# A change to a kernel

A Trainium2 kernel in raw Bass. Each change is traced through the code before it is run; then its result is given, and at the end why.

## The inputs

From the reference program:

~~~python
D_MODEL = 1024
BATCH = 1
SEQ = 512
DEPTH = 2
N_META = 16
MLA_HEADS = 8
MLA_Q_RANK = 256
MLA_KV_RANK = 128
MLA_NOPE = 64
MLA_ROPE = 32
MLA_V = 64
ROPE_THETA = 10000.0
ATT_BLOCK = 128
DN_HEADS = 4
DN_DK = 128
DN_DV = 128
DN_CONV = 4
DN_CHUNK = 64
CV_CH = 512
CV_WIDTH = 31
D_FF = 2816
N_EXPERTS = 8
TOP_K = 2
D_FF_EXPERT = 1408
ALPHA = (2 * DEPTH) ** 0.25
BETA = (8 * DEPTH) ** -0.25
EPS = 1e-6
NEG_INF = -1e30
MLA_QK = MLA_NOPE + MLA_ROPE
DN_QKV = 2 * DN_HEADS * DN_DK + DN_HEADS * DN_DV
IN_SIZES = (MLA_Q_RANK, MLA_KV_RANK, MLA_ROPE, DN_QKV, DN_HEADS * DN_DV, DN_HEADS, DN_HEADS, CV_CH, CV_CH, D_MODEL, D_MODEL, D_MODEL)
IN_COLS = sum(IN_SIZES)
kernel_name = 'hybrid_gated_mla_deltanet_conformer_moe'
~~~

The reference program's inputs, by name, type and shape:

~~~text
x: float32 [1, 512, 1024]
meta_tokens: float32 [16, 1024]
w_in: float32 [2, 1024, 6568]
mla_q_norm: float32 [2, 256]
mla_w_uq: float32 [2, 256, 768]
mla_kv_norm: float32 [2, 128]
mla_w_ukv: float32 [2, 128, 1024]
dn_conv_w: float32 [2, 4, 1536]
dn_a_log: float32 [2, 4]
dn_dt_bias: float32 [2, 4]
dn_o_norm: float32 [2, 128]
cv_dw_w: float32 [2, 31, 512]
cv_dw_b: float32 [2, 512]
cv_ln_g: float32 [2, 512]
cv_ln_b: float32 [2, 512]
w_br_mla: float32 [2, 512, 1024]
w_br_dn: float32 [2, 512, 1024]
w_br_cv: float32 [2, 512, 1024]
w_mix_out: float32 [2, 1024, 1024]
ln1_g: float32 [2, 1024]
ln1_b: float32 [2, 1024]
ln2_g: float32 [2, 1024]
ln2_b: float32 [2, 1024]
ffn_w_gate: float32 [1, 1024, 2816]
ffn_w_up: float32 [1, 1024, 2816]
ffn_w_down: float32 [1, 2816, 1024]
moe_w_router: float32 [1, 1024, 8]
moe_w_gate: float32 [1, 8, 1024, 1408]
moe_w_up: float32 [1, 8, 1024, 1408]
moe_w_down: float32 [1, 8, 1408, 1024]
~~~

## The kernel

This version passes the check below. Parts that the changes do not touch are left out, as marked.

~~~python
from contextlib import ExitStack
import numpy as np
import concourse.bass as bass
import concourse.mybir as mybir
from concourse.alu_op_type import AluOpType as ALU
F32 = mybir.dt.float32
F32R = mybir.dt.float32r
U32 = mybir.dt.uint32
I32 = mybir.dt.int32
ACT = mybir.ActivationFunctionType
AX = mybir.AxisListType.X
P = 128
D = 1024
KD = D // P
N_META, SEQ = 16, 512
T = N_META + SEQ
HALF = T // 2
DEPTH = 2
HEADS, NOPE, ROPE, VD = 8, 64, 32, 64
# ... lines 20 to 25 left out
N_EXP = 8
F_TILES = 11
CAP = 192
CT = CAP // 2
ROUNDS = -(-SEQ // CAP)
TILES = [(0, N_META)] + [(N_META + P * i, P) for i in range(SEQ // P)]
NT = len(TILES)
WIN = [s for s, _ in TILES]
LEVELS = 7
# ... lines 35 to 40 stand in the diff
SEGMENTS = [("qkv", 12), ("ba", 1), ("z", 4), ("br0", 16), ("c", 4), ("uq", 8), ("kn", 4), ("v", NT),
            ("br1", 16), ("cv", 8), ("br2", 16), ("mix", 8)]
TILE0, _n = {}, 0
for _name, _k in SEGMENTS:
    TILE0[_name] = _n
    _n += _k
assert _n == MIX_TILES
LAST_TILE = ([TILE0["qkv"] + i for i in range(12)] + [TILE0["ba"]] + [TILE0["z"] + i for i in range(4)]
             + [TILE0["br0"] + 4 * i + j for i in range(4) for j in (0, 2, 3)]
# ... lines 50 to 70 left out
    def mark(self, name, label, n=1):
        self.raised[name] = self.raised.get(name, 0) + n
        if self.first:
            assert label not in self.notes, label
            self.notes[label] = (name, self.raised[name])
        return self.sems[name], n
    def at(self, label):
        if self.first and label not in self.notes:
            return next(iter(self.sems.values())), 1
        name, value = self.notes[label]
        return self.sems[name], value
def program(nc, counts, ins, out):
    mark, at = counts.mark, counts.at
    with ExitStack() as ctx:
        _program(nc, ctx, counts, mark, at, ins, out)
def _program(nc, ctx, counts, mark, at, ins, out):
    def sb(name, shape, dt=F32, where=None):
        return (where or ctx).enter_context(nc.sbuf_tensor(name, shape, dt))
# ... lines 89 to 92 left out
    h_hi = sb("h_hi", [P, KD, T], F32R)
    h_lo = sb("h_lo", [P, KD, T], F32R)
    raw = sb("raw", [P, RAW, DEEP])
    w_hi = sb("w_hi", [P, 2, DEEP], F32R)
    w_lo = sb("w_lo", [P, 2, DEEP], F32R)
# ... lines 98 to 116 left out
    ph = ExitStack()
# ... lines 118 to 143 left out
    ph = ExitStack()
# ... lines 145 to 153 left out
    stat = sb("stat", [P, 2, 4], where=ph)
    ph.close()
    ph = ExitStack()
    u_pad = sb("u_pad", [P, 4, CV_W - 1 + T], where=ph)
    cv_o = sb("cv_o", [P, 4, T], where=ph)
    m_hi = sb("m_hi", [P, KD, T], F32R, where=ph)
    m_lo = sb("m_lo", [P, KD, T], F32R, where=ph)
    ph.close()
    ph = ExitStack()
# ... lines 163 to 168 stand in the diff
    logits = sb("logits", [P, NT, N_EXP], where=ph)
    gates = sb("gates", [P, NT, N_EXP], where=ph)
    chosen = sb("chosen", [P, NT, N_EXP], where=ph)
    g_sel = sb("g_sel", [P, NT, N_EXP], where=ph)
    slots = sb("slots", [P, 4, N_EXP + 1], where=ph)
    top_v = sb("top_v", [P, NT, 8], where=ph)
    top_i = sb("top_i", [P, NT, 8], U32, where=ph)
    top_f = sb("top_f", [P, NT, 2], where=ph)
    top_w = sb("top_w", [P, NT, 2], where=ph)
# ... lines 178 to 181 left out
    xc = sb("xc", [P, KD, 2, CAP], F32R, where=ph)
    pick = sb("pick", [P, 2, 4, CAP], F32R, where=ph)
    put = sb("put", [CT, 2, SEQ], F32R, where=ph)
    moe_g = sb("moe_g", [P, 2, CAP], where=ph)
    moe_a = sb("moe_a", [P, 2, CAP], where=ph)
    ma_hi = sb("ma_hi", [P, F_TILES, CAP], F32R, where=ph)
    ma_lo = sb("ma_lo", [P, F_TILES, CAP], F32R, where=ph)
    y_f = sb("y_f", [P, 2, CAP], where=ph)
    gate_c = sb("gate_c", [CT, 2], where=ph)
# ... lines 191 to 196 stand in the diff
    def halves(ap):
        return ap.rearrange("p (h n) -> p h n", h=2)
    def work2(i):
        return psum[:, 4 + 2 * (i % 2):6 + 2 * (i % 2), 0:HALF]
    def bank4(b):
        return psum[:, b, :].rearrange("p (h n) -> p h n", h=4)
    def flat(b0, c0, n):
        return psum[:, b0:8, :].rearrange("p b n -> p (b n)")[:, c0:c0 + n]
    def vcol(name, i=0, rows=slice(0, P)):
# ... lines 206 to 213 left out
    raw_in = [sem(f"raw_in{j}") for j in range(RAW)]
# ... lines 215 to 217 left out
    hi_done = sem("hi_done")
    lo_done = [sem("lo_even"), sem("lo_odd")]
    tile_done = sem("tile_done")
# ... lines 221 to 226 left out
    silu_done = sem("silu_done")
    act_done = sem("act_done")
    acth_done = sem("acth_done")
    actl_done = sem("actl_done")
    y_done = sem("y_done")
# ... lines 232 to 250 left out
    EXP0 = [0, EXPERTS[0]]
    def panel0(l):
        return l * MIX_PANELS + EXP0[l] * PER_EXPERT
    def tile0(l):
        return l * MIX_TILES + EXP0[l] * PER_EXPERT
# ... lines 256 to 260 left out
    def _(sp):
        sp.dma_start(acc[:], ins["h0"]).then_inc(const_in, 16)
        for name, dst in (("ident", ident), ("cum_mask", cum_mask), ("neg_ji", neg_ji), ("neg_qk", neg_qk),
                          ("level_mask", level_mask), ("meta_rows", meta_rows), ("rope", rope),
                          ("expert_no", expert_no), ("router", router)):
            sp.dma_start(dst[:], ins[name]).then_inc(const_in, 16)
        sp.dma_start(vec[:], ins["vec"][0]).then_inc(vec_in, 16)
        def load(slot, src, cols, par, count):
            sp.wait_ge(lo_done[par], count)
            sp.dma_start(raw[:, slot, 0:cols], src).then_inc(raw_in[slot], 16)
        for l in range(DEPTH):
            g0 = panel0(l)
            if l == 0:
                for j in range(RAW):
                    sp.dma_start(raw[:, j, 0:WIDE], ins["mix_panels"][0, j]).then_inc(raw_in[j], 16)
            with nc.sync.Fori(0, MIX_PANELS // RAW - (l == 0)) as i:
                for j in range(RAW):
                    q = i * RAW + j + (RAW if l == 0 else 0)
                    src = ins["mix_panels"][l, bass.ds(q, 1)].rearrange("a p n -> p (a n)")
                    first = g0 + j - (RAW if l else 0)
                    load(j, src, WIDE, first % 2, i * (RAW // 2) + (first // 2 + 1))
            g0 += MIX_PANELS
            def expert_pair(i, before):
                for x in range(2):
                    for f in range(PER_EXPERT):
                        n = x * PER_EXPERT + f
                        e = i * 2 + (EXP0[l] + x)
                        name, j, cols = ("up_panels", f, WIDE) if f < 2 * F_TILES else \
                            ("down_panels", f - 2 * F_TILES, DEEP)
                        src = ins[name][e, j] if l == 0 else \
                            ins[name][bass.ds(e, 1), j].rearrange("a p n -> p (a n)")
                        load(n % RAW, src, cols, n % 2, before + ((g0 + n - RAW) // 2 + 1))
            if l == 0:
                expert_pair(0, 0)
            else:
                rounds = rounds_of(sp)
                with nc.sync.Fori(0, rounds) as r:
                    with nc.sync.Fori(0, N_EXP // 2) as i:
                        expert_pair(i, r * (N_EXP * PER_EXPERT // 2) + i * PER_EXPERT)
# ... lines 300 to 307 left out
    def _(pool):
        nc.gpsimd.memset(ones[:], 1.0).then_inc(*mark("set_up", "ones"))
        nc.gpsimd.memset(eps[:], EPS).then_inc(*mark("set_up", "eps"))
        for l in range(DEPTH):
            if l:
                pool.wait_ge(lo_done[1], panel0(l) // 2)
            for p in range(MIX_PANELS):
                g = panel0(l) + p
                slot, s = g % RAW, g % 2
                pool.wait_ge(raw_in[slot], 16 * (g // RAW + 1))
                if p >= 2:
                    pool.wait_ge(*at((l, "tile", LAST_TILE[p - 2])))
                elif l > 0:
                    pool.wait_ge(tile_done, tile0(l) - 1 + p)
                nc.gpsimd.tensor_copy(w_hi[:, s, 0:WIDE], raw[:, slot, 0:WIDE]).then_inc(hi_done, 1)
                pool.wait_ge(hi_done, g + 1)
                nc.gpsimd.tensor_tensor(w_lo[:, s, 0:WIDE], raw[:, slot, 0:WIDE],
                                        w_hi[:, s, 0:WIDE].bitcast(F32), ALU.subtract).then_inc(lo_done[s], 1)
            g0 = panel0(l) + MIX_PANELS
# ... lines 327 to 334 stand in the diff
            else:
                rounds = rounds_of(pool)
                with nc.gpsimd.Fori(0, rounds) as r:
                    with nc.gpsimd.Fori(0, N_EXP // 2) as i:
                        for n in range(0, 2 * PER_EXPERT, 2):
                            low(n, r * (N_EXP * PER_EXPERT) + i * (2 * PER_EXPERT))
    @block.tensor
    def _(pe):
        for s_ in (m_gather, m_scat, m_turn, m_yt):
# ... lines 344 to 347 left out
            for b in banks:
                for label in last_read.get(b, ()):
                    s, n = at(label)
                    waits[id(s)] = (s, max(n, waits.get(id(s), (s, 0))[1]))
                last_read[b] = readers
            for s, n in waits.values():
                pe.wait_ge(s, n)
        def mm3(dst, w_h, w_l, x_h, x_l, start, stop):
# ... lines 356 to 367 stand in the diff
            for hf in range(2):
                last = nc.tensor.matmul(dst[:, hf, :], ones[:], src[:, hf * HALF:(hf + 1) * HALF],
                                        start=start, stop=stop)
            return last
        def tile_of(l, name, i, b0, nb, x_h, x_l, panel):
            t = TILE0[name] + i
            g = panel0(l) + panel
# ... lines 375 to 381 stand in the diff
                pe.wait_ge(m_ylo, v * 4 + (2 * (m // 4) + 1))
                pe.wait_ge(m_put, v * 3 + 4)
            for ct in range(2):
                last = nc.tensor.transpose(psum[0:CT, 2 + ct, (m % 4) * P:(m % 4 + 1) * P],
                                           y_f[:, m % 2, ct * CT:(ct + 1) * CT], ident[:])
            last.then_inc(m_yt, 1)
        def branch(l, n, p0):
            for i in range(4):
                for m in (2 * i, 2 * i + 1):
                    for part in range(2):
                        if part == 0:
                            tile_of(l, f"br{n}", 2 * m, 0, KD, h_hi, h_lo, p0 + 3 * i + m % 2)
# ... lines 394 to 397 left out
        for l in range(DEPTH):
            pe.wait_ge(*at((l, "h")))
            for i in range(12):
                tile_of(l, "qkv", i, 0, KD, h_hi, h_lo, i)
            t = TILE0["ba"]
            bt = (tile0(l) + t) % 2
            pe.wait_ge(lo_done[0], panel0(l) // 2 + 7)
            take((2 * bt, 2 * bt + 1), (l, "evac", t))
            s = (panel0(l) + 12) % 2
            for c in range(NT):
                for k in range(KD):
                    last = mm3(psum[:, 2 * bt, 8 * c:8 * c + 8], h_hi[:, k, WIN[c]:WIN[c] + P],
                               h_lo[:, k, WIN[c]:WIN[c] + P], w_hi[:, s, 8 * k:8 * k + 8],
                               w_lo[:, s, 8 * k:8 * k + 8], k == 0, k == KD - 1)
            last.then_inc(*mark("tile_done", (l, "tile", t)))
# ... lines 413 to 416 left out
            def chunk_setup(c, b):
# ... lines 418 to 420 left out
                nc.tensor.matmul(psum[:, 4, 0:4], cum_mask[:], g_tok[:, c, :], start=True, stop=True)
                nc.tensor.matmul(psum[:, 4, 4:8], ones[:], g_tok[:, c, :], start=True, stop=True)\
# ... lines 423 to 475 left out
            def recur(c, b):
# ... lines 477 to 490 left out
                last.then_inc(*mark("pe_mix", (l, "up", c)))
# ... lines 492 to 523 left out
            for i in range(4):
                tile_of(l, "z", i, 0, KD, h_hi, h_lo, 13 + i)
            branch(l, 0, 17)
            for i in range(4):
                tile_of(l, "c", i, 0, KD, h_hi, h_lo, 29 + i)
# ... lines 529 to 541 left out
            s = (panel0(l) + 35) % 2
            for c in range(NT):
                t = TILE0["v"] + c
                bt = (tile0(l) + t) % 2
                take((2 * bt, 2 * bt + 1), (l, "evac", t))
                w = slice(WIN[c], WIN[c] + P)
                mm3(psum[:, 2 * bt, :], cn_hi[:, 2, w], cn_lo[:, 2, w], w_hi[:, s, 512:1024], w_lo[:, s, 512:1024],
                    True, True).then_inc(*mark("tile_done", (l, "tile", t)))
# ... lines 550 to 576 left out
            def values(n):
# ... lines 578 to 583 left out
                for j in range(i + 1):
                    kn = TILES[j][1]
                    last = nc.tensor.matmul(psum[r:r + VD, b, 0:qn], v_tok[0:kn, j, hd * VD:(hd + 1) * VD],
# ... lines 587 to 598 left out
            for i in range(8):
                tile_of(l, "cv", i, 0, KD, h_hi, h_lo, 48 + i)
# ... lines 601 to 627 left out
            if l == 1:
                take((4,), (l, "logits"))
                for c in range(NT):
                    for k in range(KD):
                        last = mm3(psum[:, 4, 8 * c:8 * c + 8], h_hi[:, k, WIN[c]:WIN[c] + P],
                                   h_lo[:, k, WIN[c]:WIN[c] + P], router_hi[:, k, :], router_lo[:, k, :],
                                   k == 0, k == KD - 1)
                last.then_inc(*mark("rt_pe", (l, "rt_pe")))
            g0 = panel0(l) + MIX_PANELS
# ... lines 637 to 658 stand in the diff
            pe.wait_ge(*at("chosen"))
            take((5,), "slots", "load")
            for c in range(1, NT):
                dst = psum[:, 5, 8 * (c - 1):8 * c]
                for b in range(1, c):
                    nc.tensor.matmul(dst, ones[:], chosen[:, b, :], start=(b == 1), stop=False)
                nc.tensor.matmul(dst, cum_mask[:], chosen[:, c, :], start=(c == 1), stop=True)
            for c in range(1, NT):
                last = nc.tensor.matmul(psum[:, 5, 32:40], ones[:], chosen[:, c, :], start=(c == 1), stop=(c == NT - 1))
            last.then_inc(*mark("rt_pe", "columns"))
            for n in range(8):
                c, hf = n // 2, n % 2
                take((n % 4,), ("tok_lo", n))
                for j in range(4):
                    last = nc.tensor.transpose(bank4(n % 4)[:, j, :], acc[:, 4 * hf + j, WIN[c + 1]:WIN[c + 1] + P],
                                               ident[:])
                last.then_inc(*mark("rt_pe", ("tok", n)))
            take(range(8))
            def gather(slot, v1):
                pe.wait_ge(m_pick, v1 + 2)
                for m in range(KD):
                    b = 6 + m % 2
                    pe.wait_ge(m_x, v1 * KD + max(m - 1, 1) if m < 2 else v1 * KD + m)
                    for part, src in ((0, tok_hi), (1, tok_lo)):
                        for c in range(4):
                            last = nc.tensor.matmul(psum[:, b, part * CAP:(part + 1) * CAP],
# ... lines 685 to 687 left out
            def scatter(v):
                pe.wait_ge(m_yhi, v * 4 + 1)
                pe.wait_ge(m_ylo, v * 4 + 1)
                for m in range(KD):
                    b = 4 + m % 2
                    pe.wait_ge(m_add, v * KD + max(m - 1, 1) if m < 2 else v * KD + m)
                    n = 0
                    for src in (yt_hi, yt_lo):
                        for c in range(2):
                            last = nc.tensor.matmul(psum[:, b, :], src[:, c, m * P:(m + 1) * P], put[:, c, :],
# ... lines 698 to 707 stand in the diff
            with nc.tensor.Fori(0, rounds) as r:
# ... lines 709 to 715 stand in the diff
                                if part == 0:
                                    pe.wait_ge(m_y, v * KD + 1)
# ... lines 718 to 725 stand in the diff
                            cc = slice(ct * CT, (ct + 1) * CT)
                            for c in range(4):
                                last = nc.tensor.transpose(psum[0:CT, 2 + ct, c * P:(c + 1) * P],
                                                           pick[:, x, c, cc].bitcast(F32), ident[:])
                        last.then_inc(m_turn, 1)
                        pe.wait_ge(m_add, v * KD + KD)
                        for ct in range(2):
                            cc = slice(ct * CT, (ct + 1) * CT)
                            for c in range(4):
                                last = nc.tensor.matmul(psum[0:CT, 4, ct:ct + 1], pick[:, x, c, cc].bitcast(F32),
                                                        gates[:, c + 1, bass.ds(i * 2 + x, 1)],
                                                        start=(c == 0), stop=(c == 3))
                        last.then_inc(m_turn, 1)
                        gather(1 - x, v + 1)
                        for m in range(KD):
                            n = 2 * F_TILES + m
# ... lines 742 to 748 stand in the diff
                        turn_y(pe, v, KD - 1)
            scatter(rounds * N_EXP)
            norm("ln2", lambda k: pe.wait_ge(m_add, rounds * (N_EXP * KD) + (KD + 1)))
    @block.scalar
    def _(act):
        def fn(out_, in_, func, sem_, label, **kw):
            return nc.scalar.activation(out_, in_, func, **kw).then_inc(*mark(sem_, label))
        for s_ in (silu_done, m_silu, m_put, m_y, m_yhi, ma_h):
            act.sem_inc(s_, 1)
        act.wait_ge(*at("eps"))
        for l in range(DEPTH):
            if l == 0:
                act.wait_ge(const_in, 160)
                for k in range(KD):
                    fn(h_hi[:, k, :], acc[:, k, :], ACT.Copy, "act_ln", ("h0_hi", k))
            act.wait_ge(vec_in, 16 * (l + 1))
            for i in range(12 + 2):
                if i < 12:
# ... lines 767 to 770 left out
                    fn(halves(x_pad[:, i % 2, 3:3 + T]), pair(tile0(l) + t), ACT.Copy, "act_mix", (l, "evac", t))
# ... lines 772 to 777 left out
            fn(ba[:].rearrange("p a b -> p (a b)"), psum[:, 2 * ((tile0(l) + t) % 2), 0:8 * NT], ACT.Copy,
# ... lines 779 to 799 left out
            def chunk_setup(c, b):
                act.wait_ge(*at((l, "cum", c)))
                fn(cums[:, c, :], psum[:, 4, 0:8], ACT.Copy, "act_mix", (l, "cum_s", c))
# ... lines 803 to 811 left out
                fn(vtok[:, b], bank4(1), ACT.Copy, "act_mix", (l, "vtok", c))
            def level(c, b, lv, n):
                act.wait_ge(*at((l, "Xp", c, lv)))
                fn(lvl_x[:, n % 3], bank4(n % 3), ACT.Copy, "act_mix", (l, "X", c, lv))
            def level_t(c, b, lv, n):
                act.wait_ge(*at((l, "Tp", c, lv)))
                fn(dN[:, b], bank4(6 + n % 2), ACT.Copy, "act_mix", (l, "dN", c, lv))
            def recur(c, b):
                s0, n = TILES[c]
                act.wait_ge(*at((l, "up", c)))
                fn(lvl_x[:, 0], bank4(1), ACT.Copy, "act_mix", (l, "u", c))
                act.wait_ge(*at((l, "op", c)))
                fn(qkv[:, 0:4, s0:s0 + n], bank4(2)[:, :, 0:n], ACT.Copy, "act_mix", (l, "o", c))
# ... lines 825 to 848 left out
            for i in range(4):
                t = TILE0["z"] + i
                act.wait_ge(*at((l, "tile", t)))
                fn(halves(qkv[:, 8 + i, :]), pair(tile0(l) + t), ACT.Silu, "act_mix", (l, "evac", t))
            def split_hi(n):
                for i in range(4):
                    act.wait_ge(*at((l, "br_f", n, i) if n != 1 else (l, "oT", HEADS * NT - 1)))
                    fn(br_hi[:, i, :], branch_src(n)[:, i, :], ACT.Copy, "act_mix", (l, "br_hi", n, i))
            def branch(n):
                for m in range(KD):
# ... lines 859 to 862 left out
                    fn(halves(gate_s[:, m % 2, :]), pair(tile0(l) + t), ACT.Sigmoid, "act_mix", (l, "evac", t))
            split_hi(0)
            branch(0)
            for i in range(3):
                t = TILE0["c"] + i
                act.wait_ge(*at((l, "tile", t)))
                fn(halves(c_f[:, i, :]), pair(tile0(l) + t), ACT.Copy, "act_mix", (l, "evac", t))
# ... lines 870 to 877 left out
            for i in range(3):
                act.wait_ge(*at((l, "cf", i)))
                fn(cn_hi[:, i, :], c_f[:, i, :], ACT.Copy, "act_mix", (l, "cn_hi", i))
            act.wait_ge(*at((l, "k_rope")))
            for hd in range(1, HEADS):
                fn(kT[NOPE:QK, hd, :], kT[NOPE:QK, 0, :], ACT.Copy, "act_mix", (l, "kr", hd))
            for hd in range(HEADS):
# ... lines 885 to 889 left out
                fn(halves(qT[0:NOPE, hd, :]), pair(tile0(l) + t)[0:NOPE], ACT.Copy, "act_mix", (l, "evac", t))
            for i in range(4):
                t = TILE0["kn"] + i
                act.wait_ge(*at((l, "tile", t)))
                fn(halves(kT[0:NOPE, 2 * i, :]), pair(tile0(l) + t)[0:NOPE], ACT.Copy, "act_mix", (l, "kn0", i))
                fn(halves(kT[0:NOPE, 2 * i + 1, :]), pair(tile0(l) + t)[NOPE:P], ACT.Copy, "act_mix", (l, "evac", t))
            for c in range(NT):
                t = TILE0["v"] + c
                act.wait_ge(*at((l, "tile", t)))
                fn(v_tok[:, c, :], psum[:, 2 * ((tile0(l) + t) % 2), :], ACT.Copy, "act_mix", (l, "evac", t))
            items = [(hd, i) for hd in range(HEADS) for i in range(NT)]
            def pt_evac(n):
# ... lines 902 to 906 left out
                fn(probsT[0:N_META, n % 2, 0, 0:qn], flat(0, 0, qn)[0:N_META], ACT.Copy, "act_mix",
                   (l, "pT0", n) if i else (l, "pT", n))
                if i:
                    fn(probsT[:, n % 2, 1:i + 1, :], flat(0, P, P * i).rearrange("p (j n) -> p j n", n=P), ACT.Copy,
                       "act_mix", (l, "pT", n))
            def o_evac(n):
# ... lines 913 to 916 left out
                fn(att_o[r:r + VD, hd // 2, q0:q0 + qn], psum[r:r + VD, 2 + n % 2, 0:qn], ACT.Copy, "act_mix",
# ... lines 918 to 935 left out
            for i in range(4):
# ... lines 937 to 942 left out
                fn(halves(gate_s[:, i % 2, :]), pair(tile0(l) + t), ACT.Sigmoid, "act_mix", (l, "evac", t))
            act.wait_ge(*at((l, "cv_sum")))
            fn(halves(gate_s[:, 0, :]), work2(0), ACT.Copy, "act_mix", (l, "cv_mu"), scale=1 / 512)
# ... lines 946 to 957 left out
            for m in range(KD):
                act.wait_ge(*at((l, "merged", m)))
                fn(m_hi[:, m, :], acc[:, m, :], ACT.Copy, "act_mix", (l, "m_hi", m))
            def norm(which):
                act.wait_ge(*at((l, which, "sum")))
                fn(halves(gate_s[:, 0, :]), work2(0), ACT.Copy, "act_ln", (l, which, "mu"), scale=1 / D)
# ... lines 964 to 971 left out
                for k in range(KD):
# ... lines 973 to 975 left out
                    if not (which == "ln2" and l == DEPTH - 1):
                        act.wait_ge(*at((l, which, "out", k)))
                        fn(h_hi[:, k, :], acc[:, k, :], ACT.Copy, "act_ln", (l, which, "hi", k))
            norm("ln1")
            e0 = EXP0[l]
            t0 = (l + 1) * MIX_TILES + EXP0[l] * PER_EXPERT
            g0 = (l + 1) * MIX_PANELS + EXP0[l] * PER_EXPERT
            if l == 1:
                act.wait_ge(*at((l, "rt_pe")))
                act.dma_start(column_no[:], ins["column_no"]).then_inc(const_in, 16)
                fn(logits[:].rearrange("p a b -> p (a b)"), psum[:, 4, 0:8 * NT], ACT.Copy, "rt_act", (l, "logits"))
                act.wait_ge(*at((l, "w_arg")))
                fn(top_w[:, :, 1:2], top_w[:, :, 1:2], ACT.Exp, "rt_act", (l, "w_exp"))
                for n in range(8):
                    act.wait_ge(*at(("tok", n)))
                    fn(tok_hi[:, n // 2, 512 * (n % 2):512 * (n % 2) + 512], psum[:, n % 4, :], ACT.Copy, "rt_act",
                       ("tok_hi", n))
            act.wait_ge(lo_done[0], g0 // 2)
            act.wait_ge(lo_done[1], g0 // 2)
# ... lines 995 to 1040 stand in the diff
                        act.wait_ge(m_turn, v * 2 + 3)
                        nc.scalar.activation(gate_c[:], psum[0:CT, 4, 0:2], ACT.Copy).then_inc(m_put, 1)
                        for m in range(KD):
                            n = x * PER_EXPERT + 2 * F_TILES + m
                            act.wait_ge(tile_done, before + (t0 + n + 1))
# ... lines 1046 to 1053 stand in the diff
                                half = slice(512 * (m // 4), 512 * (m // 4) + 512)
                                for ct in range(2):
                                    nc.scalar.activation(yt_hi[:, ct, half], psum[0:CT, 2 + ct, :], ACT.Copy,
                                                         scale=gate_c[:, ct:ct + 1]).then_inc(m_yhi, 1)
            norm("ln2")
    @block.vector
    def _(dve):
        def tt(out_, a, b, op, sem_, label):
            return nc.vector.tensor_tensor(out_, a, b, op).then_inc(*mark(sem_, label))
# ... lines 1063 to 1069 left out
        def remainder(lo, full, hi, sem_, label):
            return tt(lo, full, hi.bitcast(F32), ALU.subtract, sem_, label)
        for s_ in (act_done, y_done, m_pick, m_x, m_act, ma_l, m_ylo, m_add):
# ... lines 1073 to 1077 left out
        for l in range(DEPTH):
            dve.wait_ge(vec_in, 16 * (l + 1))
            if l == 0:
                for k in range(KD):
                    dve.wait_ge(*at(("h0_hi", k)))
                    remainder(h_lo[:, k, :], acc[:, k, :], h_hi[:, k, :], "dve_ln",
# ... lines 1084 to 1119 left out
            def chunk_setup(c, b):
# ... lines 1121 to 1125 left out
                tt(eneg[:, c, :], cums[:, c, 4:8], cums[:, c, 0:4], ALU.subtract, "dve_mix", (l, "tot", c))
# ... lines 1127 to 1129 left out
                tt(wk[:, 1], bank4(5), bc(cums[:, c, 0:4], 2, P), ALU.subtract, "dve_mix", (l, "diff", c))
# ... lines 1131 to 1150 left out
            def level(c, b, lv, n):
# ... lines 1152 to 1155 left out
                tt(dT[:, b], base, bank4(3 + n % 3), ALU.subtract, "dve_mix", (l, "dT", c, lv))
            def recur(c, b):
# ... lines 1158 to 1164 left out
                tt(lvl_e[:, 0], vtok[:, b], lvl_e[:, 0], ALU.subtract, "dve_mix", (l, "R", c))
# ... lines 1166 to 1203 left out
            def branch(n):
                for m in range(KD):
# ... lines 1206 to 1208 left out
                    if n == 0:
                        tt(halves(acc[:, m, :]), pair(tile0(l) + t), halves(gate_s[:, m % 2, :]), ALU.mult, "dve_mix",
                           (l, "evac", t))
                    else:
                        if m >= 2:
                            dve.wait_ge(*at((l, "merge", n, m - 2) if n == 1 else (l, "merged", m - 2)))
                        tt(halves(tmp_s[:, m % 2, :]), pair(tile0(l) + t), halves(gate_s[:, m % 2, :]), ALU.mult,
# ... lines 1216 to 1224 left out
            kr = pair(tile0(l) + t)
# ... lines 1226 to 1242 left out
            for hd in range(HEADS):
# ... lines 1244 to 1249 left out
                qr = pair(tile0(l) + t)
# ... lines 1251 to 1291 left out
            for i in range(4):
# ... lines 1293 to 1295 left out
                tt(halves(u_pad[:, i, CV_W - 1:]), pair(tile0(l) + t), halves(gate_s[:, i % 2, :]), ALU.mult,
# ... lines 1297 to 1310 left out
            for i in range(4):
                dve.wait_ge(*at((l, "cv_o", i)))
                tt(cv_o[:, i, :], cv_o[:, i, :], gate_s[:, 0, :], ALU.subtract, "dve_mix", (l, "cv_c", i))
# ... lines 1314 to 1324 left out
            for m in range(KD):
# ... lines 1326 to 1328 left out
                stt(halves(acc[:, m, :]), halves(h_hi[:, m, :].bitcast(F32)), ALPHA, pair(tile0(l) + t), ALU.mult,
                    ALU.add, "dve_mix", (l, "evac", t))
                dve.wait_ge(*at((l, "evac", t)))
                stt(acc[:, m, :], h_lo[:, m, :].bitcast(F32), ALPHA, acc[:, m, :], ALU.mult, ALU.add, "dve_ln",
                    (l, "ln1", "x", m))
            def norm(which, ready):
# ... lines 1335 to 1337 left out
                for k in range(KD):
                    tt(acc[:, k, :], acc[:, k, :], gate_s[:, 0, :], ALU.subtract, "dve_ln", (l, which, "c", k))
# ... lines 1340 to 1347 left out
                for k in range(KD):
                    dve.wait_ge(*at((l, which, "hi", k)))
                    remainder(h_lo[:, k, :], acc[:, k, :], h_hi[:, k, :], "dve_ln",
                              ready if k == KD - 1 else (l, which, "lo", k))
            norm("ln1", (l, "h_mid"))
            def start_sums():
                for m in range(KD):
                    ts(acc[:, m, :], h_hi[:, m, :].bitcast(F32), ALPHA, None, ALU.mult, None, "y_init", (l, "y0", m))
                    dve.wait_ge(*at((l, "y0", m)))
                    stt(acc[:, m, :], h_lo[:, m, :].bitcast(F32), ALPHA, acc[:, m, :], ALU.mult, ALU.add, "y_init",
                        (l, "y1", m))
                dve.wait_ge(*at((l, "y1", KD - 1)))
            dve.wait_ge(*at((l, "h_mid")))
            e0 = EXP0[l]
            t0 = (l + 1) * MIX_TILES + EXP0[l] * PER_EXPERT
            g0 = (l + 1) * MIX_PANELS + EXP0[l] * PER_EXPERT
            if l == 1:
# ... lines 1365 to 1372 left out
                tt(top_w[:, :, 1:2], top_v[:, :, 1:2], top_v[:, :, 0:1], ALU.subtract, "rt_dve", (l, "w_arg"))
# ... lines 1374 to 1380 left out
                for j, dst in ((0, gates), (1, g_sel)):
                    tt(dst[:], bc(expert_no[:], 1, NT), bc(top_f[:, :, j], 2, N_EXP), ALU.is_equal, "rt_dve",
# ... lines 1383 to 1390 left out
                    tt(dst[:], dst[:], bc(top_w[:, :, j], 2, N_EXP), ALU.mult, "rt_dve", (l, "weighted", j))
# ... lines 1392 to 1395 left out
                cols4 = psum[:, 5, 0:32].rearrange("p (a b) -> p a b", b=N_EXP)
                tt(slots[:, :, 0:N_EXP], cols4, chosen[:, 1:NT, :], ALU.mult, "rt_dve", "slots")
                nc.vector.reduce_max(load_max[:, 0:1], psum[:, 5, 32:40], AX).then_inc(*mark("rt_dve", "load"))
# ... lines 1399 to 1401 left out
                ts(slots[:, :, N_EXP:], slots[:, :, 0:1], float(-CAP), None, ALU.add, None, "rt_dve", "slots2")
                ts(load_max[:, 1:2], load_max[:, 0:1], float(CAP), 1.0, ALU.is_gt, ALU.add, "rt_dve", "over1")
                ts(load_max[:, 2:3], load_max[:, 0:1], float(2 * CAP), None, ALU.is_gt, None, "rt_dve", "over2")
                dve.wait_ge(*at("over2"))
                tt(rounds_i[:], load_max[:, 1:2], load_max[:, 2:3], ALU.add, "rt_dve", "rounds")
                for n in range(8):
                    dve.wait_ge(*at(("tok_hi", n)))
                    part = slice(512 * (n % 2), 512 * (n % 2) + 512)
                    tt(tok_lo[:, n // 2, part], psum[:, n % 4, :], tok_hi[:, n // 2, part].bitcast(F32), ALU.subtract,
                       "rt_dve", ("tok_lo", n))
            dve.wait_ge(lo_done[0], g0 // 2)
            dve.wait_ge(lo_done[1], g0 // 2)
# ... lines 1414 to 1424 stand in the diff
                        cnt = e * F_TILES + f
                        dve.wait_ge(silu_done, cnt + 2)
                        dve.wait_ge(tile_done, t0 + n + 2)
                        if cnt >= 2:
# ... lines 1429 to 1445 stand in the diff
            def make_pick(e1, slot):
                nc.vector.tensor_tensor(pick[:, slot], bc(column_no[:], 1, 4),
                                        slots[:, :, e1].broadcast_to([P, 4, CAP]), ALU.is_equal).then_inc(m_pick, 1)
            def copy_x(v1):
                for m in range(KD):
                    dve.wait_ge(m_gather, v1 * KD + m + 2)
                    nc.vector.tensor_copy(xc[:, m].rearrange("p a n -> p (a n)"), psum[:, 6 + m % 2, 0:2 * CAP])\
                        .then_inc(m_x, 1)
            def add_y(v):
                for m in range(KD):
                    dve.wait_ge(m_scat, v * KD + m + 2)
                    nc.vector.tensor_tensor(acc[:, m, N_META:T], acc[:, m, N_META:T], psum[:, 4 + m % 2, :],
# ... lines 1458 to 1460 left out
            nc.vector.memset(put[:].bitcast(F32), 0.0).then_inc(*mark("rt_dve", "z2"))
            dve.wait_ge(*at("z2"))
            dve.wait_ge(const_in, 176)
            make_pick(bass.ds(0, 1), 0)
            rounds = rounds_of(dve)
            copy_x(0)
            start_sums()
            with nc.vector.Fori(0, rounds) as r:
# ... lines 1469 to 1474 stand in the diff
                        make_pick(bass.ds(i * 2 + (x + 1), 1), 1 - x)
                        for f in range(F_TILES):
                            n = x * PER_EXPERT + 2 * f
                            dve.wait_ge(m_silu, v * F_TILES + f + 2)
                            dve.wait_ge(tile_done, before + (t0 + n + 2))
# ... lines 1480 to 1495 stand in the diff
                                    dve.wait_ge(m_yhi, v * 4 + (2 * (m // 4) + ct + 2))
                                    nc.vector.scalar_tensor_tensor(
                                        out=yt_lo[:, ct, half], in0=psum[0:CT, 2 + ct, :], scalar=gate_c[:, ct:ct + 1],
                                        in1=yt_hi[:, ct, half].bitcast(F32), op0=ALU.mult, op1=ALU.subtract)\
                                        .then_inc(m_ylo, 1)
                dve.wait_ge(m_pick, r * N_EXP + (N_EXP + 2))
                nc.vector.tensor_scalar(slots[:], slots[:], float(CAP), None, ALU.subtract).then_inc(m_shift, 1)
                dve.wait_ge(m_shift, r + 1)
# ... lines 1504 to 1506 left out
def blocks(w, cols):
    w = w[:, cols]
    return np.ascontiguousarray(w.reshape(-1, P, len(cols)).transpose(1, 0, 2)).reshape(P, -1)
def mixer_panels(w_in, w_uq, w_ukv, w_br, w_out):
# ... lines 1511 to 1533 left out
    part = lambda hd, c0: np.arange(hd * (NOPE + VD) + c0, hd * (NOPE + VD) + c0 + 64)
    out.append(np.concatenate([blocks(w_ukv, np.concatenate([part(2 * i, c0), part(2 * i + 1, c0)]))
# ... lines 1536 to 1545 left out
def host_arrays(a):
# ... lines 1547 to 1554 left out
    experts = [tuple(w[0][:, x * FE:(x + 1) * FE] for w in (a["ffn_w_gate"], a["ffn_w_up"]))
               + (a["ffn_w_down"][0][x * FE:(x + 1) * FE],) for x in range(EXPERTS[0])]
# ... lines 1557 to 1590 left out
    got["column_no"] = np.broadcast_to(np.arange(CAP, dtype=f)[None, :], (P, CAP))
# ... lines 1592 to 1608 left out
~~~

## The check

Each version is built for the chip and then run in the instruction-level simulator with its race detector on. The run must end, and the outputs must be finite and agree with the reference within bounds. A version can fail by a data race, a semaphore race, a deadlock, NaN or inf, wrong values, a read of memory that it has not written, or a refusal by the build. The simulator fills memory that was never written with NaN and refuses most reads of bytes that still belong to an earlier tile.

## Change 1, to the kernel above

~~~diff
--- before.py
+++ after.py
@@ -35,6 +35,7 @@
 MIX_PANELS = 76
 MIX_TILES = 102
 RAW = 4
+AHEAD = 4
 WIDE, DEEP = KD * P, F_TILES * P
 EXPERTS = (2, N_EXP)
 PER_EXPERT = 2 * F_TILES + KD
@@ -163,6 +164,7 @@
     act_f = sb("act_f", [P, 2, T], where=ph)
     act_hi = sb("act_hi", [P, F_TILES, T], F32R, where=ph)
     act_lo = sb("act_lo", [P, F_TILES, T], F32R, where=ph)
+    more_w = sb("more_w", [P, 2, 2, DEEP], F32R, where=ph)
     ph.close()
     ph = ExitStack()
     column_no = sb("column_no", [P, CAP], where=ph)
@@ -191,6 +193,12 @@
     ph.close()
     yt_hi, yt_lo = (x[0:CT].rearrange("p a t -> p (a t)")[:, 0:2 * D].rearrange("p (c d) -> p c d", c=2)
                     for x in (br_hi, br_lo))
+    more_w1 = [x[:].rearrange("p a t -> p (a t)")[:, 0:2 * DEEP].rearrange("p (a n) -> p a n", a=2)
+               for x in (h_hi, h_lo)]
+    def ffn_w(l, n, part):
+        if n % 4 < 2:
+            return (w_hi, w_lo)[part][:, n % 4, :]
+        return more_w[:, n % 4 - 2, part, :] if l == 0 else more_w1[n % 4 - 2][:, part, :]
     psum = ctx.enter_context(nc.psum_tensor("psum", [P, 8, 512], F32))
     def pair(t):
         return psum[:, 2 * (t % 2):2 * (t % 2) + 2, 0:HALF]
@@ -327,8 +335,8 @@
             def low(n, before):
                 cols = WIDE if n % PER_EXPERT < 2 * F_TILES else DEEP
                 pool.wait_ge(hi_done, before + (g0 + n + 1))
-                nc.gpsimd.tensor_tensor(w_lo[:, 0, 0:cols], raw[:, n % RAW, 0:cols],
-                                        w_hi[:, 0, 0:cols].bitcast(F32), ALU.subtract).then_inc(lo_done[0], 1)
+                nc.gpsimd.tensor_tensor(ffn_w(l, n, 1)[:, 0:cols], raw[:, n % RAW, 0:cols],
+                                        ffn_w(l, n, 0)[:, 0:cols].bitcast(F32), ALU.subtract).then_inc(lo_done[0], 1)
             if l == 0:
                 for n in range(0, 2 * PER_EXPERT, 2):
                     low(n, 0)
@@ -356,12 +364,12 @@
             nc.tensor.matmul(dst, w_h, x_h, start=start, stop=False)
             nc.tensor.matmul(dst, w_l, x_h, start=False, stop=False)
             return nc.tensor.matmul(dst, w_h, x_l, start=False, stop=stop)
-        def product(dst, s, b0, nb, x_h, x_l):
+        def product(dst, w_h, w_l, b0, nb, x_h, x_l):
             for k in range(nb):
                 cols = slice((b0 + k) * P, (b0 + k + 1) * P)
                 for hf in range(2):
                     tok = slice(hf * HALF, (hf + 1) * HALF)
-                    last = mm3(dst[:, hf, :], w_hi[:, s, cols], w_lo[:, s, cols], x_h[:, k, tok], x_l[:, k, tok],
+                    last = mm3(dst[:, hf, :], w_h[:, cols], w_l[:, cols], x_h[:, k, tok], x_l[:, k, tok],
                                k == 0, k == nb - 1)
             return last
         def sum_rows(dst, src, start, stop):
@@ -375,7 +383,7 @@
             pe.wait_ge(lo_done[g % 2], g // 2 + 1)
             bt = (tile0(l) + t) % 2
             take((2 * bt, 2 * bt + 1), (l, "evac", t))
-            product(pair(bt), (panel0(l) + panel) % 2, b0, nb, x_h, x_l).then_inc(*mark("tile_done", (l, "tile", t)))
+            product(pair(bt), w_hi[:, g % 2], w_lo[:, g % 2], b0, nb, x_h, x_l).then_inc(*mark("tile_done", (l, "tile", t)))
         def turn_y(pe, v, m):
             pe.wait_ge(m_y, v * KD + m + 2)
             if m % 4 == 0:
@@ -637,22 +645,30 @@
             t0 = tile0(l) + MIX_TILES
             if l == 0:
                 take((0, 1, 2, 3))
-                with nc.tensor.Fori(0, EXPERTS[0]) as e:
-                    with nc.tensor.Fori(0, F_TILES) as f:
+                for e in range(EXPERTS[0]):
+                    def up(f, j):
                         for part in range(2):
-                            pe.wait_ge(lo_done[part], e * (PER_EXPERT // 2) + f + (g0 // 2 + 1))
+                            pe.wait_ge(lo_done[part], f + (e * (PER_EXPERT // 2) + g0 // 2 + 1))
                             if part == 0:
-                                pe.wait_ge(silu_done, e * F_TILES + f + 1)
+                                pe.wait_ge(silu_done, f + (e * F_TILES + 1))
                                 pe.wait_ge(y_done, e * KD + 1)
                             else:
-                                pe.wait_ge(act_done, e * F_TILES + f + 1)
-                            product(pair(part), part, 0, KD, h_hi, h_lo).then_inc(tile_done, 1)
-                    with nc.tensor.Fori(0, KD // 2) as m2:
-                        for part in range(2):
-                            pe.wait_ge(actl_done, e * F_TILES + F_TILES)
-                            pe.wait_ge(lo_done[part], e * (PER_EXPERT // 2) + m2 + (g0 // 2 + F_TILES + 1))
-                            pe.wait_ge(y_done, e * KD + m2 * 2 + 1)
-                            product(pair(part), part, 0, F_TILES, act_hi, act_lo).then_inc(tile_done, 1)
+                                pe.wait_ge(act_done, f + (e * F_TILES + 1))
+                            product(pair(part), ffn_w(l, j + part, 0), ffn_w(l, j + part, 1), 0, KD, h_hi, h_lo)\
+                                .then_inc(tile_done, 1)
+                    j0 = e * PER_EXPERT
+                    with nc.tensor.Fori(0, F_TILES // 2) as f2:
+                        for y in range(2):
+                            up(f2 * 2 + y, j0 + 2 * y)
+                    up(F_TILES - 1, j0 + 2 * (F_TILES - 1))
+                    pe.wait_ge(actl_done, e * F_TILES + F_TILES)
+                    with nc.tensor.Fori(0, KD // 4) as m4:
+                        for y in range(4):
+                            pe.wait_ge(lo_done[y % 2], m4 * 2 + ((g0 + j0) // 2 + F_TILES + y // 2 + 1))
+                            pe.wait_ge(y_done, m4 * 4 + max(e * KD + y, 1))
+                            j = j0 + 2 * F_TILES + y
+                            product(pair(y), ffn_w(l, j, 0), ffn_w(l, j, 1), 0, F_TILES, act_hi, act_lo)\
+                                .then_inc(tile_done, 1)
                 counts.raised["tile_done"] += EXPERTS[l] * PER_EXPERT
                 norm("ln2", lambda k: pe.wait_ge(y_done, 1 + EXPERTS[0] * KD - (KD - 1 - k)))
                 continue
@@ -698,10 +714,10 @@
                                                     start=(n == 0), stop=(n == 3))
                             n += 1
                     last.then_inc(m_scat, 1)
-            def products(dst, s, nb, x_h, x_l):
+            def products(dst, j, nb, x_h, x_l):
                 for k in range(nb):
                     cols = slice(k * P, (k + 1) * P)
-                    last = mm3(dst, w_hi[:, s, cols], w_lo[:, s, cols], x_h(k), x_l(k), k == 0, k == nb - 1)
+                    last = mm3(dst, ffn_w(l, j, 0)[:, cols], ffn_w(l, j, 1)[:, cols], x_h(k), x_l(k), k == 0, k == nb - 1)
                 return last
             rounds = rounds_of(pe)
             gather(0, 0)
@@ -709,7 +725,7 @@
                 with nc.tensor.Fori(0, N_EXP // 2) as i:
                     for x in range(2):
                         v = r * N_EXP + i * 2 + x
-                        with nc.tensor.Fori(0, F_TILES) as f:
+                        def up(f, j):
                             for part in range(2):
                                 pe.wait_ge(lo_done[part], v * (PER_EXPERT // 2) + f + (g0 // 2 + 1))
                                 pe.wait_ge(m_x, v * KD + KD + 1)
@@ -718,8 +734,13 @@
                                     pe.wait_ge(m_silu, v * F_TILES + f + 1)
                                 else:
                                     pe.wait_ge(m_act, v * F_TILES + f + 1)
-                                products(psum[:, part, 0:CAP], part, KD, lambda k: xc[:, k, 0, :],
+                                products(psum[:, part, 0:CAP], j + part, KD, lambda k: xc[:, k, 0, :],
                                          lambda k: xc[:, k, 1, :]).then_inc(tile_done, 1)
+                        j0 = x * PER_EXPERT
+                        with nc.tensor.Fori(0, F_TILES // 2) as f2:
+                            for y in range(2):
+                                up(f2 * 2 + y, j0 + 2 * y)
+                        up(F_TILES - 1, j0 + 2 * (F_TILES - 1))
                         scatter(v)
                         pe.wait_ge(m_put, v * 3 + 1)
                         for ct in range(2):
@@ -742,7 +763,7 @@
                             pe.wait_ge(lo_done[m % 2], v * (PER_EXPERT // 2) + ((g0 + n) // 2 + 1))
                             pe.wait_ge(ma_l, v * F_TILES + F_TILES + 1)
                             pe.wait_ge(m_y, v * KD + max(m - 1, 1) if m < 2 else v * KD + m)
-                            products(psum[:, m % 2, 0:CAP], m % 2, F_TILES, lambda k: ma_hi[:, k, :],
+                            products(psum[:, m % 2, 0:CAP], j0 + n, F_TILES, lambda k: ma_hi[:, k, :],
                                      lambda k: ma_lo[:, k, :]).then_inc(tile_done, 1)
                             if m:
                                 turn_y(pe, v, m - 1)
@@ -995,46 +1016,47 @@
             def heads(n, before):
                 cols = WIDE if n % PER_EXPERT < 2 * F_TILES else DEEP
                 act.wait_ge(raw_in[n % RAW], before * (16 // RAW) + 16 * ((g0 + n) // RAW + 1))
-                act.wait_ge(tile_done, before + (t0 + n - 1))
-                nc.scalar.activation(w_hi[:, n % 2, 0:cols], raw[:, n % RAW, 0:cols], ACT.Copy).then_inc(hi_done, 1)
+                act.wait_ge(tile_done, before + (t0 + n - 3))
+                nc.scalar.activation(ffn_w(l, n, 0)[:, 0:cols], raw[:, n % RAW, 0:cols], ACT.Copy).then_inc(hi_done, 1)
             if l == 0:
-                heads(0, 0)
-                heads(1, 0)
+                for n in range(AHEAD):
+                    heads(n, 0)
                 for e in range(EXPERTS[0]):
                     for f in range(F_TILES):
                         n = e * PER_EXPERT + 2 * f
                         cnt = e * F_TILES + f
-                        heads(n + 2, 0)
                         act.wait_ge(tile_done, t0 + n + 1)
                         if cnt >= 2:
                             act.wait_ge(act_done, cnt)
                         nc.scalar.activation(halves(gate_s[:, f % 2, :]), pair(0), ACT.Silu).then_inc(silu_done, 1)
-                        heads(n + 3, 0)
+                        heads(n + 4, 0)
                         act.wait_ge(act_done, cnt + 2)
                         nc.scalar.activation(act_hi[:, f, :], act_f[:, f % 2, :], ACT.Copy).then_inc(acth_done, 1)
+                        heads(n + 5, 0)
                     for m in range(KD):
                         n = e * PER_EXPERT + 2 * F_TILES + m
-                        if n + 2 < 2 * PER_EXPERT:
-                            heads(n + 2, 0)
+                        if n + AHEAD < 2 * PER_EXPERT:
+                            heads(n + AHEAD, 0)
                 norm("ln2")
                 continue
+            act.wait_ge(*at((l, "y1", KD - 1)))
             rounds = rounds_of(act)
             with nc.scalar.Fori(0, rounds) as r:
                 with nc.scalar.Fori(0, N_EXP // 2) as i:
                     before = r * (N_EXP * PER_EXPERT) + i * (2 * PER_EXPERT)
-                    heads(0, before)
-                    heads(1, before)
+                    for n in range(AHEAD):
+                        heads(n, before)
                     for x in range(2):
                         v = r * N_EXP + i * 2 + x
                         for f in range(F_TILES):
                             n = x * PER_EXPERT + 2 * f
-                            heads(n + 2, before)
                             act.wait_ge(tile_done, before + (t0 + n + 1))
                             act.wait_ge(m_act, v * F_TILES + max(f, 1))
                             nc.scalar.activation(moe_g[:, f % 2, :], psum[:, 0, 0:CAP], ACT.Silu).then_inc(m_silu, 1)
-                            heads(n + 3, before)
+                            heads(n + 4, before)
                             act.wait_ge(m_act, v * F_TILES + f + 2)
                             nc.scalar.activation(ma_hi[:, f, :], moe_a[:, f % 2, :], ACT.Copy).then_inc(ma_h, 1)
+                            heads(n + 5, before)
                         act.wait_ge(m_turn, v * 2 + 2)
                         for ct in range(2):
                             nc.scalar.activation(put[:, ct, :], psum[0:CT, 2 + ct, :], ACT.Copy).then_inc(m_put, 1)
@@ -1046,8 +1068,8 @@
                             if m >= 2:
                                 act.wait_ge(m_yt, v * KD + m)
                             nc.scalar.activation(y_f[:, m % 2, :], psum[:, m % 2, 0:CAP], ACT.Copy).then_inc(m_y, 1)
-                            if n + 2 < 2 * PER_EXPERT:
-                                heads(n + 2, before)
+                            if n + AHEAD < 2 * PER_EXPERT:
+                                heads(n + AHEAD, before)
                             if m % 4 == 3:
                                 act.wait_ge(m_yt, v * KD + m + 2)
                                 act.wait_ge(m_put, v * 3 + 4)
@@ -1414,11 +1436,12 @@
             def low(n, before):
                 cols = WIDE if n % PER_EXPERT < 2 * F_TILES else DEEP
                 dve.wait_ge(hi_done, before + (g0 + n + 1))
-                nc.vector.tensor_tensor(w_lo[:, 1, 0:cols], raw[:, n % RAW, 0:cols],
-                                        w_hi[:, 1, 0:cols].bitcast(F32), ALU.subtract).then_inc(lo_done[1], 1)
+                nc.vector.tensor_tensor(ffn_w(l, n, 1)[:, 0:cols], raw[:, n % RAW, 0:cols],
+                                        ffn_w(l, n, 0)[:, 0:cols].bitcast(F32), ALU.subtract).then_inc(lo_done[1], 1)
             if l == 0:
                 start_sums()
                 low(1, 0)
+                low(3, 0)
                 for e in range(EXPERTS[0]):
                     for f in range(F_TILES):
                         n = e * PER_EXPERT + 2 * f
@@ -1429,17 +1452,17 @@
                             dve.wait_ge(actl_done, cnt - 1)
                         nc.vector.tensor_tensor(halves(act_f[:, f % 2, :]), pair(1), halves(gate_s[:, f % 2, :]),
                                                 ALU.mult).then_inc(act_done, 1)
-                        low(n + 3, 0)
                         dve.wait_ge(acth_done, cnt + 1)
                         nc.vector.tensor_tensor(act_lo[:, f, :], act_f[:, f % 2, :], act_hi[:, f, :].bitcast(F32),
                                                 ALU.subtract).then_inc(actl_done, 1)
+                        low(n + 5, 0)
                     for m in range(KD):
                         n = e * PER_EXPERT + 2 * F_TILES + m
                         dve.wait_ge(tile_done, t0 + n + 1)
                         nc.vector.tensor_tensor(halves(acc[:, m, :]), halves(acc[:, m, :]), pair(n), ALU.add)\
                             .then_inc(y_done, 1)
-                        if m % 2 == 1 and n + 2 < 2 * PER_EXPERT:
-                            low(n + 2, 0)
+                        if m % 2 == 1 and n + AHEAD < 2 * PER_EXPERT:
+                            low(n + AHEAD, 0)
                 dve.wait_ge(y_done, 1 + EXPERTS[0] * KD)
                 norm("ln2", (l + 1, "h"))
                 continue
@@ -1469,6 +1492,7 @@
                 with nc.vector.Fori(0, N_EXP // 2) as i:
                     before = r * (N_EXP * PER_EXPERT) + i * (2 * PER_EXPERT)
                     low(1, before)
+                    low(3, before)
                     for x in range(2):
                         v = r * N_EXP + i * 2 + x
                         dve.wait_ge(m_gather, v * KD + KD + 1)
@@ -1480,16 +1504,16 @@
                             dve.wait_ge(ma_l, v * F_TILES + max(f, 1))
                             nc.vector.tensor_tensor(moe_a[:, f % 2, :], psum[:, 1, 0:CAP], moe_g[:, f % 2, :],
                                                     ALU.mult).then_inc(m_act, 1)
-                            low(n + 3, before)
                             dve.wait_ge(ma_h, v * F_TILES + f + 2)
                             nc.vector.tensor_tensor(ma_lo[:, f, :], moe_a[:, f % 2, :], ma_hi[:, f, :].bitcast(F32),
                                                     ALU.subtract).then_inc(ma_l, 1)
+                            low(n + 5, before)
                         add_y(v)
                         copy_x(v + 1)
                         for m in range(KD):
                             n = x * PER_EXPERT + 2 * F_TILES + m
-                            if m % 2 == 1 and n + 2 < 2 * PER_EXPERT:
-                                low(n + 2, before)
+                            if m % 2 == 1 and n + AHEAD < 2 * PER_EXPERT:
+                                low(n + AHEAD, before)
                             if m % 4 == 3:
                                 half = slice(512 * (m // 4), 512 * (m // 4) + 512)
                                 for ct in range(2):
~~~

### Trace

1. The hunks in order.
 - `AHEAD = 4` is a new constant.
 - `more_w` is [P, 2, 2, DEEP] F32R, placed after `act_lo` in the layer-0 expert phase.
 - `more_w1` views `h_hi`/`h_lo`; `ffn_w(l, n, part)` selects one of four weight slots by n % 4.
 - Pool `low`: even panels go to slots 0 and 2.
 - PE: `product` takes operands. Layer 0 is unrolled over `e`, with `up` and two Foris, new `y_done` values, and `lo_done` waits written anew with the same values. Layer 1 gets `up`, and `products` takes a panel number.
 - ACT: `heads` waits for `tile_done` at n - 3. Four heads run first, then n+4, n+5 and n+AHEAD. A wait on `y1` is added in layer 1.
 - DVE: `low(3)` is added, `low(n+3)` becomes a later `low(n+5)`, and down lows use n+AHEAD.

2. Space and bounds. Layer-0 phase: `act_f` 4224 + `act_hi` 23232 + `act_lo` 23232 + `more_w` 22528 = 73216 B. The printed layer-1 phase has `xc` 12288, `pick` 6144, `put` 4096, `moe_g`/`moe_a` 3072, `ma_hi`/`ma_lo` 16896, `y_f` 1536, `column_no` 768, and about 1.2 KB of small tiles. `tok_hi`/`tok_lo` are declared in left-out lines; their indices imply 32768 B, and if they sit in this phase it is about 77.8 KB, already above the new total. The full total cannot be formed. For `more_w1`, a row of `h_hi` is 8*528 = 4224 elements and 2*1408 = 2816 are taken, so it is inside.

3. Does the slot number agree between producer and consumer? PER_EXPERT is 30 and a pair is 60, divisible by 4. Layer 0, e=1: j0=30, f=3 gives f2=1, y=1, panel 30+6+part. PE uses `j + part` = 32+part; 36 % 4 = 32 % 4 = 0. Last: `up(10, j0+20)` gives panels 50 and 51, exact. Down m=5: m4=1, y=1, j=30+22+1=53, true panel 57, both slot 1. Layer 1: `j0 + n` is the number inside the pair, and `before` is a multiple of 60. All agree.

4. Is a slot overwritten while PE reads it? `heads(n)` waits `tile_done >= before + (t0+n-3)`. Panel n-4 is complete at t0+(n-4)+1, the same number. Pool and DVE `low` wait `hi_done` for n, so the low half inherits it. PE waits for `lo_done`, which follows the high half. The Trainium skill states that matmuls complete in program order, so the count is meaningful.

5. The first heads have weaker waits: `heads(0)` now asks only t0-3 = 99 and `heads(1)` 100. Could mixer tiles 100 to 102 still be reading `w_hi[:, 0]` or `[:, 1]`? ACT passes `norm("ln1")` first, whose `act.wait_ge(*at((l, which, "sum")))` needs sums of an `acc` that DVE writes from every mix tile. In layer 1 `rt_pe` comes later still. The suspicion closes there.

6. Does `more_w` land on live mixer bytes? It covers offsets 50688 to 73216. The conv phase is 8928 + 8448 + 16896 + 16896 = 51168, so 480 bytes of `m_lo` overlap, plus whatever earlier phases held. The `m_lo` reads belong to the mix tiles, closed by the `sum` wait. DVE's and Pool's first writes to it follow ACT's `hi_done`. On leaving layer 0, the printed ACT writer of `x_pad` follows a layer-1 tile, behind PE's reads. Pool's next mixer writes touch `w_hi[:, 0]` at `tile_done >= 161`. Slots 0 and 1 were last used by panels 56 and 57, done at 159 and 160.

7. Layer 1 puts weights over `h_hi`/`h_lo`. Who still reads them? PE's logits do, and ACT waits `rt_pe`. DVE's `start_sums` does, ending at `(l, "y1", KD - 1)`, which ACT now waits for before `heads(2)`. Gather and token transposes use `tok_*` and `acc`. The final `norm("ln2")` skips the ACT `h_hi` copy, and its sums follow all products on PE. `y1` for m=7 is the last `y_init` increment of that layer, issued by one engine, so the value is unambiguous.

8. Can that wait deadlock? DVE reaches `start_sums` after `make_pick`, `rounds_of` and `copy_x(0)`. `copy_x(0)` needs PE `gather(0, 0)`, which needs `m_pick >= 2` (one initial, one pick) and an `m_x` seeded by DVE. None needs an ACT head. ACT issued the `column_no` DMA and `tok_hi` earlier. There is no cycle.

9. Layer 0 up order. ACT runs heads 0 to 3, silu(0), head 4 (tile 0 done, raw 4 after low 0), `act_hi(0)`, head 5 (tile 1 done, raw 5 after low 1). DVE runs low 1, low 3, mult(0), `act_lo(0)`, low 5. The wait in low 5 is for head 5, which needs only `act_done`, already given. Middle f=5: heads 14, 15, low 15. Last f=10: heads 24, 25, low 25. Down e=0: heads 26 to 33, lows 27, 29, 31, 33. e=1, f=0 continues with heads 34, 35 and low 35. No panel is skipped or repeated; e=1 ends at 59 through the `n + AHEAD` guard.

10. Layer 0 down waits. Values of `m4*4 + max(e*KD+y, 1)`: e=0 gives 1,1,2,3,5,5,6,7. With the initial 1, m=2 needs add 0 and has value 2. m=4 asks four adds where three suffice; add 3 depends on tile 3 only, plus low 27 before it, whose head needs tile 23. No cycle. For e=1, m=0 gives 8, while the silu read of pair(0) is covered by `actl_done >= 22`. `lo_done` at e=1, m=7: m4*2 + 53 + 11 + 1 + 1 = 68, and panel 76+59 = 135 gives 135//2+1 = 68.

11. Layer 1 down, the tightest chain. ACT at m=3 does `y_f`, head 29 (tile 25 done, raw 29 after low 25), then waits `m_yt` for turn 3. PE turns 3 after tile 26, whose low half is Pool's after head 26 at m=0. DVE low 29 follows head 29, then `yt_lo`. PE's turn 4 comes after tile 27, whose low 27 was done at DVE m=1, and waits `m_ylo` from m=3. Head 31 needs raw 31, after low 27. At m=7 head 33 needs tile 29 and raw after low 29. Every link points backwards.

12. Pair boundary in layer 1: `heads(0, before)` asks tile 56 of the previous pair, and `heads(3)` asks tile 59. Raw 3 waits for low 59, issued by DVE at m=3 of x=1. DVE then runs low 1 and low 3 before the up loop. PE's f=2 needs low 5, given after `ma_lo(0)`. The chain is complete.

13. Semaphores and operands. In the expert phase `hi_done` is incremented by ACT alone, `lo_done[0]` by Pool, `lo_done[1]` by DVE. Handover to Pool in layer 1 waits `lo_done[1] >= 68`, after DVE saw head 59. New operands are F32R SBUF tiles on partition 0, used by Pool, DVE, ACT and PE exactly within 1408 columns; no PSUM operand reaches Pool.

14. Weighing: no fault was found. The riskiest new access is ACT's write of slots 2 and 3 over `h_hi`/`h_lo` in layer 1, closed by `act.wait_ge(*at((l, "y1", KD - 1)))` with `rt_pe` before it. What remains is uncertainty over left-out lines. The forecast is a pass.

Verdict before the run: it passes the check (chance of passing: 87 in 100).

### Result

The version passed the check.

## Why change 1 passed

A near version failed with a data race:

~~~text
PsumBankConflict: PSUM bank conflict (core 0): PE WRITE(psum) and the earlier DVE READ(psum) both use PSUM bank 0, partitions 0-31, and nothing orders them: the earlier instruction is DVE instruction #759 and engine PE is only synchronized with DVE instructions through #757.
Prior Instruction I-20768 : DVE TensorTensor wait:S[tile_done]>=125 out=[dt.float32@acc_set:[[4224, 128], [1, 528]]] in=[dt.float32@acc_set:[[4224, 128], [1, 528]], dt.float32@psum_set:[[4096, 128], [512, 2], [1, 264]]] op=AluOpType.add  update:S[y_done]++1
[cut]
~~~

From that version to this one:

~~~diff
--- before.py
+++ after.py
@@ -666,5 +666,5 @@
                         for y in range(4):
                             pe.wait_ge(lo_done[y % 2], m4 * 2 + ((g0 + j0) // 2 + F_TILES + y // 2 + 1))
-                            pe.wait_ge(y_done, m4 * 4 + max(e * KD + y - 1, 1))
+                            pe.wait_ge(y_done, m4 * 4 + max(e * KD + y, 1))
                             j = j0 + 2 * F_TILES + y
                             product(pair(y), ffn_w(l, j, 0), ffn_w(l, j, 1), 0, F_TILES, act_hi, act_lo)\
~~~

The easiest place to break is the reuse of two PSUM pairs in layer 0's down tiles. Tile m writes `pair(y)`, the banks of tile m-2, so DVE's add of m-2 must have finished. `y_done` starts at 1, so that is `y_done >= e * KD + m`. The passing `pe.wait_ge(y_done, m4 * 4 + max(e * KD + y, 1))` gives 1, 1, 2, 3, 5, 5, 6, 7 for e=0, never below the need.

The near version subtracts one inside the `max`. For e=0, m=2 it asks 1, already met by the initial value. The message's DVE add waits `S[tile_done]>=125`. With t0 = 102 and `t0 + n + 1`, n is 22, so it is the add of m=0, reading pair 0. The unordered PE write in bank 0 is likely tile m=2. The passing value 2 demands exactly that add.

The deciding count comes from the code. That PE and DVE must not share a bank and quadrant unordered comes from the message and the Trainium skill's PSUM page, which says the hardware does not arbitrate. The near version on a chip: not run.

The other new risk, layer-1 weights over `h_hi`/`h_lo`, is held by `act.wait_ge(*at((l, "y1", KD - 1)))` and the earlier `rt_pe` wait.

The trace in hindsight. The forecast was right. Step 10 decided it: it listed 1,1,2,3,5,5,6,7 and found that m=2 needs the add of m=0, the wait the near version loses.

Step 2 is false in "it is about 77.8 KB": its listed tiles, `gate_c` and the inferred `tok_hi`/`tok_lo` sum to 78,760 B. That still exceeds 73,216.

Step 9 is false in "needs only act_done": head 5 also needs `raw_in` for panel 5 and `tile_done >= t0 + 2`, as the same step had said earlier.

Steps 2, 5 and 6 rested partly on left-out lines: the `tok` tiles, the norm code and the other layer-1 writers. The pass settles these doubts for the simulator's check.

To carry over. When a rolled loop over two PSUM pairs is unrolled by four, recompute the release wait for each tile: tile m needs the reader of tile m-2 finished, with the semaphore's initial value counted in. Check the first trip that reuses a pair, where a clamp such as `max(..., 1)` can hide a count that is one short.
